# A change to a kernel

A Trainium2 kernel in raw Bass. Each change is traced through the code before it is run; then its result is given, and at the end why.

## The inputs

From the reference program:

~~~python
D_MODEL = 1024
BATCH = 1
SEQ = 1024
DEPTH = 2
DEC_BATCH = 1
DEC_SEQ = 32
PAST_LEN = 1024
CHUNK = 64
QBLOCK = 128
D_MIX = D_MODEL
M_HEADS = 8
M_DK = 64
M_DV = 64
M_WIDTH = M_HEADS * M_DV
A_HEADS = 8
NOPE_DIM = 64
ROPE_DIM = 32
V_DIM = 64
A_WIDTH = A_HEADS * V_DIM
Q_RANK = 256
KV_RANK = 256
ROPE_THETA = 10000.0
D_FF = -(-8 * D_MODEL // (3 * 256)) * 256
RMS_EPS = 1e-6
F_BIAS_INIT = 3.0
ATTN_SCALE = (NOPE_DIM + ROPE_DIM) ** -0.5
IN_SIZES = (M_HEADS * M_DK, M_HEADS * M_DK, M_WIDTH, M_WIDTH, 2 * M_HEADS, Q_RANK, KV_RANK, ROPE_DIM)
D_IN = 2 * M_HEADS * M_DK + 2 * M_WIDTH + 2 * M_HEADS + Q_RANK + KV_RANK + ROPE_DIM
kernel_name = "hymba_mlstm_mla_streaming_step"
_drawn_inputs = setup_inputs
def setup_inputs(seed: int = 0) -> dict:
    key = jax.random.key(seed)
    ks = jax.random.split(key, 24)
    f32 = jnp.float32
    def nrm(k, shape, scale):
        return jax.random.normal(k, shape, f32) * scale
    def gain(k, shape):
        return 1.0 + 0.05 * jax.random.normal(k, shape, f32)
    b_gates = jnp.concatenate([nrm(ks[8], (DEPTH, M_HEADS), 0.1),
                               F_BIAS_INIT + nrm(ks[9], (DEPTH, M_HEADS), 0.5)], axis=-1)
    return {
        "x_prompt": nrm(ks[0], (BATCH, SEQ, D_MODEL), 1.0),
        "x_sample": nrm(ks[1], (DEC_BATCH, DEC_SEQ, D_MODEL), 1.0),
        "cache_ckv": nrm(ks[2], (DEPTH, DEC_BATCH, PAST_LEN, KV_RANK), 1.0),
        "cache_krope": nrm(ks[3], (DEPTH, DEC_BATCH, PAST_LEN, ROPE_DIM), 1.0),
        "state_mlstm_C": nrm(ks[4], (DEPTH, DEC_BATCH, M_HEADS, M_DK, M_DV), 0.5),
        "state_mlstm_n": nrm(ks[5], (DEPTH, DEC_BATCH, M_HEADS, M_DK), 0.5),
        "state_mlstm_m": nrm(ks[6], (DEPTH, DEC_BATCH, M_HEADS), 1.0),
        "g_pre_mix": gain(ks[10], (DEPTH, D_MODEL)),
        "g_post_mix": gain(ks[11], (DEPTH, D_MODEL)),
        "g_pre_ffn": gain(ks[12], (DEPTH, D_MODEL)),
        "g_post_ffn": gain(ks[13], (DEPTH, D_MODEL)),
        "w_in": nrm(ks[7], (DEPTH, D_MODEL, D_IN), D_MODEL ** -0.5),
        "b_gates": b_gates,
        "g_mlstm_head": gain(ks[14], (DEPTH, M_WIDTH)),
        "g_q_norm": gain(ks[15], (DEPTH, Q_RANK)),
        "w_uq": nrm(ks[16], (DEPTH, Q_RANK, A_HEADS * (NOPE_DIM + ROPE_DIM)), Q_RANK ** -0.5),
        "g_kv_norm": gain(ks[17], (DEPTH, KV_RANK)),
        "w_ukv": nrm(ks[18], (DEPTH, KV_RANK, A_HEADS * (NOPE_DIM + V_DIM)), KV_RANK ** -0.5),
        "w_out": nrm(ks[19], (DEPTH, D_MIX, D_MODEL), D_MIX ** -0.5),
        "w_ffn_in": nrm(ks[20], (DEPTH, D_MODEL, 2 * D_FF), D_MODEL ** -0.5),
        "w_ffn_out": nrm(ks[21], (DEPTH, D_FF, D_MODEL), D_FF ** -0.5),
    }
def setup_inputs(seed=0):
    import zlib
    import numpy as np
    out = dict(_drawn_inputs(seed))
    spreads = {}
    factors = {'g_q_norm': 4.183}
    for name, (base, spread) in spreads.items():
        noise = np.random.default_rng([zlib.crc32(name.encode()), seed]).standard_normal(out[name].shape)
        drawn = base * np.exp(spread * noise) if base else spread * noise
        out[name] = jnp.asarray(drawn.astype(out[name].dtype))
    for name, factor in factors.items():
        out[name] = (out[name] * factor).astype(out[name].dtype)
    return out
~~~

## The kernel

This version passes the check below. Parts that the changes do not touch are left out, as marked.

~~~python
from contextlib import ExitStack
import concourse.bass as bass
from concourse import mybir
F32 = mybir.dt.float32
F32R = mybir.dt.float32r
ALU = mybir.AluOpType
ACT = mybir.ActivationFunctionType
AX = mybir.AxisListType.X
P = 128
D = 1024
KT = D // P
SEQ, DEC, PAST = 1024, 32, 1024
T = SEQ + DEC
NG = 3
TG = T // NG
LAYERS = 2
HEADS, HD = 8, 64
PAIRS = HEADS // 2
ROPE = 32
RANK = 256
# ... lines 21 to 23 left out
CH = 9
TP = CH * P
CG = 3
KEYS = T + PAST
HB = HD + 1
SLAB = 1024
BANK = 512
# ... lines 31 to 46 left out
NORMS = 6
# ... lines 48 to 61 left out
STAGES = ("q", "kv0", "kv1", "v", "sample", "max0", "max1", "max2", "max3", "mrow", "turn", "out")
def encoder_step(nc, a, o):
    with ExitStack() as ctx:
        def sb(name, cols, dt=F32, rows=P):
            return ctx.enter_context(nc.sbuf_tensor(name, [rows, cols], dt))
        def sem(name):
            return ctx.enter_context(nc.semaphore(name))
        X = sb("residual", KT * T)
        Y = sb("branch", KT * T)
        HH, HL = sb("act_hi", KT * T, F32R), sb("act_lo", KT * T, F32R)
        RH, RL = sb("small_hi", 3 * SLAB + 64, F32R), sb("small_lo", 3 * SLAB + 64, F32R)
        RAW = sb("slab_raw", 2 * SLAB)
        SH, SL = sb("slab_hi", 2 * SLAB, F32R), sb("slab_lo", 2 * SLAB, F32R)
        W2 = sb("work", 2 * T)
        SS = sb("sum_squares", T)
        RS = sb("rstd", T)
        N4 = sb("gates_by_token", CH * 32)
        UROW = sb("b_minus_m", TP, rows=8)
        IDN = sb("identity", P)
        ONES = sb("ones", P)
        CM = sb("causal", P)
        CONST = sb("constants", 2)
# ... lines 84 to 86 left out
        GC = sb("gain_latent", LAYERS * 4)
        BG = sb("gate_bias", LAYERS * 3, rows=8)
        SEL = sb("pair_select", PAIRS * P, rows=8)
        DEC_ALL = sb("decay_by_pair", PAIRS * CH)
        SMALL = sb("small", 64)
        PS = ctx.enter_context(nc.psum_tensor("acc", [P, 8 * BANK], F32))
        x_spill = nc.dram_tensor("x_spill", [P, KT * T], F32, kind="Internal").ap()
        def bank(b, w, rows=(0, P), off=0):
            return PS[rows[0]:rows[1], b * BANK + off:b * BANK + off + w]
        def pset(s, rows=(0, P)):
            return PS[rows[0]:rows[1], 3 * s * BANK:3 * (s + 1) * BANK].rearrange("p (n c) -> p n c", n=3)[:, :, 0:TG]
        def by(ap, n):
            return ap.rearrange("p (n c) -> p n c", n=n)
# ... lines 100 to 105 left out
        def yt(k):
            return Y[:, k * T:(k + 1) * T]
        QT, KTT, VT, OM = X[:, 0:TP], X[:, TP:2 * TP], X[:, 2 * TP:3 * TP], X[:, 3 * TP:3 * TP + T]
# ... lines 109 to 112 left out
        def cs(c, rows=(0, P), cols=(0, 2 * HB)):
            return X[rows[0]:rows[1], C0 + c * 2 * HB + cols[0]:C0 + c * 2 * HB + cols[1]]
        def gt(i, c0=0, c1=TP):
            return X[0:8, i * TP + c0:i * TP + c1]
        G4 = 5 * TP
        QTS = (QT, Y[:, 4 * T:4 * T + TP])
        KTS = (KTT, Y[:, 4 * T + TP:4 * T + 2 * TP])
# ... lines 120 to 125 stand in the diff
        VO, PO = SEQ, 2 * SEQ
        QF, VTF, VS = 0, T, T + KEYS
        PF = VS + 17 * HD
        KRF, TRIG = 5280, 7360
        CACHE = 4 * T
        KRRAW = 7 * T
        KH, KL = (HH[:, KTO:KTO + SEQ], SH[:, SLAB:2 * SLAB]), (HL[:, KTO:KTO + SEQ], SL[:, SLAB:2 * SLAB])
        QH, QL = (RH[:, 0:SEQ], HH[:, KTO + SEQ:KTO + 2 * SEQ]), (RL[:, 0:SEQ], HL[:, KTO + SEQ:KTO + 2 * SEQ])
        KF = X[:, KRF:KRF + KEYS]
        PTS = RS[:, 0:9 * DEC]
# ... lines 136 to 141 left out
        tile_done = sem("tile_done")
        emptied = [sem("set_emptied0"), sem("set_emptied1")]
# ... lines 144 to 146 left out
        csq_ready, csq_added = sem("csq_ready"), sem("csq_added")
        ms_ready, rs_ready = sem("ms_ready"), sem("rs_ready")
# ... lines 149 to 153 left out
        state_loaded, state_stored, states_ready = sem("state_loaded"), sem("state_stored"), sem("states_ready")
        kv_turned, vx_ready, kw_ready, upd_ready = sem("kv_turned"), sem("vx_ready"), sem("kw_ready"), sem("upd_ready")
        um_ready, u_ready, dm_ready, pt_ready = sem("um_ready"), sem("u_ready"), sem("dm_ready"), sem("pt_ready")
        st_ready, w_ready, num_ready = sem("st_ready"), sem("w_ready"), sem("num_ready")
        ms_head, rr_ready, hn_ready, ht_ready = sem("ms_head"), sem("rr_ready"), sem("hn_ready"), sem("ht_ready")
        mout_done = sem("mout_done")
# ... lines 160 to 166 stand in the diff
        qhi_ready, khi_ready, vt_ready, kf_ready = sem("qhi_ready"), sem("khi_ready"), sem("vt_ready"), sem("kf_ready")
        q_split, k_split = sem("q_split"), sem("k_split")
        v_turned, v_staged, vhi_ready, v_ready = sem("v_turned"), sem("v_staged"), sem("vhi_ready"), sem("v_ready")
# ... lines 170 to 184 left out
        def _(sp):
# ... lines 186 to 190 left out
            def slab(l, slot, use, source):
                sp.wait_ge(raw_free[slot], l * RAW_USES[slot] + use + 1)
                dst = RAW[:, slot * SLAB:(slot + 1) * SLAB]
                if len(source.shape) == 4:
                    dst, source = dst.rearrange("p (k c) -> p k c", k=KT), source.rearrange("l p k c -> (l p) k c")
                sp.dma_start(dst, source).then_inc(raw_landed[slot], 16)
            with sp.Fori(0, LAYERS) as l:
                one = bass.ds(l, 1)
                sp.wait_ge(raw_free[0], l * RAW_USES[0] + 1)
                g = RAW[:, 0:SLAB].rearrange("p (k c) -> p k c", k=KT)
                for dst, src, n in ((0, COL_G, 8), (32, COL_G + 8, 8), (64, COL_KR, 32), (96, COL_KR + 16, 16), (112, COL_KR, 16)):
                    sp.dma_start(g[:, :, dst:dst + n], w_in[one, :, :, src:src + n].rearrange("l p k c -> (l p) k c")).then_inc(gate_raw_landed, 16)
# ... lines 203 to 241 left out
        def _(pool):
# ... lines 243 to 245 left out
            def split(l, slot, use, landed, count, to=None, to_use=None):
                to, to_use = (slot, use) if to is None else (to, to_use)
                pool.wait_ge(landed, count)
# ... lines 249 to 253 left out
                pool.tensor_tensor(lo, raw, hi, ALU.subtract).then_inc(slab_ready[to], 1)
# ... lines 255 to 258 left out
            def before_norm(l, i):
# ... lines 260 to 265 left out
                for k in LO_POOL:
                    pool.wait_ge(hi_ready, (l * 2 + i) * KT + k + 1)
                    pool.tensor_tensor(HL[:, k * T:(k + 1) * T], yt(k), HH[:, k * T:(k + 1) * T], ALU.subtract).then_inc(h_ready_pool, 1)
            with pool.Fori(0, LAYERS) as l:
# ... lines 270 to 278 left out
                def lo_parts(p, h):
                    hd = (l * PAIRS + p) * 2 + h
                    pool.wait_ge(qhi_ready, hd + 1)
                    pool.tensor_tensor(QL[h][0:96], X[0:96, QF:QF + SEQ], QH[h][0:96], ALU.subtract).then_inc(q_split, 1)
                    pool.wait_ge(khi_ready, hd + 1)
                    pool.tensor_tensor(KL[h][0:64], KF[0:64, 0:SEQ], KH[h][0:64], ALU.subtract).then_inc(k_split, 1)
# ... lines 285 to 290 stand in the diff
                pool.memset(RL[:, VO:VO + SEQ].bitcast(F32), 0.0)
                pool.drain()
                for i in range(2):
                    for rows, value in ((KH, 1.0), (KL, 0.0), (QL, 0.0)):
                        pool.memset(rows[i][96:97].bitcast(F32), value)
# ... lines 296 to 317 left out
        def _(pe):
# ... lines 319 to 326 left out
            def product_step(l, slot, slot_use, s, set_use, k, frees=()):
# ... lines 328 to 332 left out
                for n in range(NG):
# ... lines 334 to 338 left out
                    pe.matmul(out, wl, HH[:, x], start=False, stop=False)
                    mm = pe.matmul(out, wh, HL[:, x], start=False, stop=k == KT - 1)
# ... lines 341 to 347 left out
            def h_tile(l, i):
                def wait(k):
                    if k in LO_POOL:
                        pe.wait_ge(h_ready_pool, (l * 2 + i) * len(LO_POOL) + LO_POOL.index(k) + 1)
# ... lines 352 to 361 stand in the diff
                w = P if c < CH - 1 else DEC
                pe.wait_ge(x_loaded[c // 2], 16)
                if c >= 4:
                    pe.wait_ge(in_taken, c - 3)
                for k in range(KT):
                    src = Y[:, c * D + k * P:c * D + (k + 1) * P] if c < CH - 1 else W2[0:DEC, k * P:(k + 1) * P]
                    mm = pe.transpose(bank(2 * (c % 4), w, off=k * P), src, IDN[0:w, 0:w])
                mm.then_inc(in_turned, 1)
            pe.wait_ge(in_taken, CH)
            with pe.Fori(0, LAYERS) as l:
                mean_square(l, 0, sq_added, l * SUMS + SUMS_OF[1])
# ... lines 373 to 381 left out
                def fill(p, a, b):
                    for t in range(a, b):
                        i, k = t // KT, t % KT
                        mm = product_step(l, i % 2, SLOT_PAIRS[i % 2] + 2 * p + i // 2, 0, SET_PAIRS + 4 * p + i, k,
                                          frees=(1 - i % 2,) if i else ())
                        if k == KT - 1:
                            mm.then_inc(tile_done, 1)
                def mlstm(p, par, free_last=True):
# ... lines 390 to 393 left out
                    last = slice((CH - 1) * P, CH * P)
# ... lines 395 to 397 left out
                    pe.transpose(bank(7, P, off=P), KTS[par][:, last], IDN[:, :]).then_inc(kv_turned, 1)
# ... lines 399 to 416 left out
                    for g in range(3):
# ... lines 418 to 443 left out
                        fill(p + 1, f + 4, f + 8)
                        pe.wait_ge(hn_ready, n + 1)
                        for c in range(CG):
                            mm = pe.transpose(bank(6, P, off=c * P), HBUF[:, c * P:(c + 1) * P], IDN[:, :])
                        mm.then_inc(ht_ready, 1)
                    fill(p + 1, 30, 32)
# ... lines 450 to 452 left out
                fill(0, 0, 4 * KT)
# ... lines 454 to 456 left out
                    mlstm(2 * i + 1, 1)
                    mlstm(2 * i + 2, 0)
# ... lines 459 to 488 stand in the diff
                        if h == 0:
                            wait_slab(l, 0, SLOT_HEADS[0] + p)
                        pe.wait_ge(attn_out, hd + 1)
                        for n in range(NG):
                            for k in range(2):
                                w = slice(k * 512 + h * 256, k * 512 + h * 256 + P)
                                x = slice(CQ + k * T + n * TG, CQ + k * T + (n + 1) * TG)
                                mm = three(bank(n, TG), SH[:, w], SL[:, w], HH[:, x], HL[:, x], k == 0, k == 1)
# ... lines 497 to 540 left out
                    elif stage == "turn":
# ... lines 542 to 549 left out
                        pe.transpose(bank(0, DEC, (0, DEC), 8 * DEC), SS[0:DEC, 0:DEC], IDN[0:DEC, 0:DEC]).then_inc(ss_turned, 1)
# ... lines 551 to 563 left out
                def attend(p, h, np, nh):
# ... lines 565 to 569 left out
                    for b in range(NB + 2):
# ... lines 571 to 577 left out
                        if b >= 2:
# ... lines 579 to 581 left out
                            par = (b - 2) % 2 * BANK
                            v, pr = slice(VO + kt * P, VO + (kt + 1) * P), slice(PO + par, PO + par + w)
# ... lines 584 to 587 left out
                            first, last = kt == 0, kt == (3 if q0 < 512 else 7)
                            pe.matmul(out, RH[:, v], RH[:, pr], start=first, stop=False)
                            pe.matmul(out, RL[:, v], RH[:, pr], start=False, stop=False)
                            pe.matmul(out, RH[:, v], RL[:, pr], start=False, stop=last).then_inc(pv_done, 1)
# ... lines 592 to 601 stand in the diff
                with pe.Fori(0, PAIRS - 1) as p:
                    attend(p, 1, p + 1, 0)
                    attend(p + 1, 0, p + 1, 1)
# ... lines 605 to 610 left out
                mean_square(l, 3, sq_added, l * SUMS + SUMS_OF[2])
                mean_square(l, 4, sq_added, l * SUMS + SUMS_OF[3])
# ... lines 613 to 651 left out
            pe.wait_ge(x_ready, (LAYERS + 1) * KT)
            for c in range(CH):
                w = P if c < CH - 1 else DEC
                if c >= 4:
                    pe.wait_ge(out_staged, c - 3)
                for k in range(KT):
                    mm = pe.transpose(bank(2 * (c % 4), P, (0, w), k * P), X[:, k * T + c * P:k * T + c * P + w], IDN[:, :])
                mm.then_inc(out_turned, 1)
        @block.scalar
        def _(act):
            def square(l, i, k, src):
                act.activation(W2[:, (k % 2) * T:(k % 2 + 1) * T], src, ACT.Square).then_inc(sq_ready, 1)
            def squares_of_x(l, i, ready):
                for k in range(KT):
                    act.wait_ge(ready, l * KT + k + 1)
# ... lines 667 to 677 stand in the diff
                    act.activation(HH[:, k * T:(k + 1) * T], yt(k), ACT.Copy).then_inc(hi_ready, 1)
            act.dma_start(IDN[:, :], a["identity"]).then_inc(const_loaded, 16)
            act.dma_start(CM[:, :], a["causal"]).then_inc(const_loaded, 16)
            act.dma_start(BM[:, :], a["pair_mask"]).then_inc(const_loaded, 16)
            act.dma_start(SEL[:, :], a["pair_select"]).then_inc(const_loaded, 16)
            act.dma_start(CONST[:, :], a["constants"]).then_inc(const_loaded, 16)
            for c in range(0, CH - 1, 2):
                act.dma_start(Y[:, c * D:(c + 2) * D].rearrange("p (c d) -> p c d", c=2),
                              a["x_prompt"][0, c * P:(c + 2) * P, :].rearrange("(c p) d -> p c d", p=P)).then_inc(x_loaded[c // 2], 16)
            act.dma_start(W2[0:DEC, 0:D], a["x_sample"][0, :, :]).then_inc(x_loaded[4], 16)
            with nc.allow_non_contiguous_dma("gains, once"):
                for i, name in enumerate(("g_pre_mix", "g_post_mix", "g_pre_ffn", "g_post_ffn")):
                    for j in range(LAYERS):
# ... lines 691 to 705 left out
                act.dma_start(ONES[:, :], a["ones"]).then_inc(const_loaded, 16)
                act.dma_start(SMALL[:, :], a["zeros"]).then_inc(const_loaded, 16)
            act.wait_ge(const_loaded, CONSTS)
            with act.Fori(0, LAYERS) as l:
                one = bass.ds(l, 1)
# ... lines 711 to 718 left out
                act.activation(gt(3, 0, T), gt(3, 0, T), ACT.Ln, bias=CONST[0:8, 1:2]).then_inc(softplus_ready, 1)
# ... lines 720 to 725 left out
                with nc.allow_non_contiguous_dma("last m of each head"):
                    act.dma_start(o["m_prompt"][one, 0, :].rearrange("l h -> h l"), SMALL[0:8, 7:8], allow_slow_non_contiguous=True).then_inc(m_stored, 16)
                    act.dma_start(o["m_sample"][one, 0, :].rearrange("l h -> h l"), SMALL[0:8, 8:9], allow_slow_non_contiguous=True).then_inc(m_stored, 16)
                def fill(p, par, a, b):
                    for i in range(a // KT, b // KT):
                        act.wait_ge(tile_done, l * TILES + TILE_PAIRS + 4 * p + i + 1)
                        if isinstance(p, int) and p == PAIRS:
                            dst, func, scale = X[:, i * T:(i + 1) * T], ACT.Copy, 1.0
                        else:
                            dst, func, scale = ((QTS[par], ACT.Copy, 1.0), (KTS[par], ACT.Copy, HD ** -0.5), (VT, ACT.Copy, 1.0),
                                                (OMS[par], ACT.Sigmoid, 1.0))[i]
                        act.activation(by(dst[:, 0:T], 3), pset(0), func, scale=scale).then_inc(emptied[0], 1)
                def mlstm(p, par):
# ... lines 739 to 744 left out
                    act.activation(vx[:, 0:CH - 1], PS[:, 3 * BANK:5 * BANK].rearrange("p (c h e) -> p c h e", c=CH - 1, h=2), ACT.Copy).then_inc(vx_ready, 1)
                    act.wait_ge(state_stored, u * 128 + 16)
# ... lines 747 to 752 left out
                    def exps(g):
                        act.wait_ge(dm_ready, u * 3 + g + 1)
                        for h in range(2):
                            for c in range(CG):
                                q = PTG[g % 2][:, (3 * h + c) * P:(3 * h + c + 1) * P]
                                j = (g * CG + c) * 32 + 24 + h
                                bias = N4[:, j + 2 * p:j + 2 * p + 1] if isinstance(p, int) else N4[:, bass.ds(j + 2 * p, 1)]
                                e = act.activation(q, q, ACT.Exp, bias=bias)
                        e.then_inc(pt_ready, 1)
                    exps(0)
                    for g in range(3):
                        n = u * 3 + g
                        f = 6 + 8 * g
                        fill(p + 1, 1 - par, f, f + 4)
                        if g < 2:
                            exps(g + 1)
                        act.wait_ge(ms_head, n + 1)
                        act.activation(SMALL[:, 48:54], SMALL[:, 48:54], ACT.Ln, bias=CONST[:, 0:1], scale=1.0 / HD)
# ... lines 771 to 776 stand in the diff
                            act.dma_start(o[cn][one, 0, bass.ds(2 * p + h, 1), :, :].rearrange("l h d e -> (l h d) e"), cs(c, r, (j, j + HD)))\
# ... lines 778 to 784 stand in the diff
                    mlstm(2 * i + 1, 1)
                    mlstm(2 * i + 2, 0)
                mlstm(PAIRS - 1, 1)
                act.wait_ge(mout_done, (l + 1) * PAIRS * 3 + 1)
                act.dma_start(Y[:, CACHE:CACHE + 2048].rearrange("p (t c) -> p t c", t=8),
                              a["cache_ckv"][one, 0, :, :].rearrange("l (t p) c -> p (l t) c", p=P)).then_inc(cache_loaded, 16)
# ... lines 791 to 825 stand in the diff
                        act.wait_ge(q_proj, hd + 1)
                        act.wait_ge(q_split, hd)
                        act.activation(by(X[0:64, QF:QF + T], 3), pset(0, (0, 64)), ACT.Copy).then_inc(qnope_ready, 1)
                        act.wait_ge(qf_ready, hd + 1)
                        act.activation(QH[h][0:96], X[0:96, QF:QF + SEQ], ACT.Copy).then_inc(qhi_ready, 1)
                    elif stage in ("kv0", "kv1"):
                        r = int(stage[2])
                        n = 3 - r
                        act.wait_ge(kv_proj, hd * 2 + r + 1)
                        act.activation(by(X[64:128, VTF + r * 1248:VTF + r * 1248 + n * 416], n),
                                       by(PS[64:128, 0:n * BANK], n)[:, :, 0:416], ACT.Copy).then_inc(vt_ready, 1)
                        if r == 0:
                            act.wait_ge(kf_ready, hd * 2 + 1)
                            act.activation(KH[h][0:64], KF[0:64, 0:SEQ], ACT.Copy).then_inc(khi_ready, 1)
                    elif stage == "sample":
                        act.wait_ge(ss_max, hd + 1)
                        act.activation(by(SS[0:DEC, :], 3), pset(0, (0, DEC)), ACT.Exp, bias=SMALL[0:DEC, 21:22], scale=SCALE,
                                       accum_out=SMALL[0:DEC, 22:23]).then_inc(ss_exp, 1)
                    elif stage == "mrow":
                        act.wait_ge(mrow_turned, hd + 1)
                        act.activation(QH[h][96:97], PS[0:1, BANK:BANK + SEQ], ACT.Copy, scale=-1.0).then_inc(mrow_ready, 1)
                def finish(p, h):
# ... lines 848 to 850 left out
                    act.activation(W2[0:64, 0:SEQ], W2[0:64, 0:SEQ], ACT.Exp, scale=-1.0).then_inc(rden_ready, 1)
                def attend(p, h, np, nh):
                    hd = (l * PAIRS + p) * 2 + h
                    for b in range(NB + 2):
                        if b < NB:
# ... lines 856 to 861 left out
                            act.activation(X[:, f], bank(3 + b % 3, w), ACT.Exp, scale=SCALE).then_inc(p_exp, 1)
# ... lines 863 to 865 left out
                            act.activation(RH[:, PO + b % 2 * BANK:PO + b % 2 * BANK + w], X[:, f], ACT.Copy).then_inc(p_hi, 1)
                            if b == 0:
# ... lines 868 to 872 left out
                                act.activation(RH[:, VO:VO + SEQ].rearrange("p (t c) -> p t c", t=8)[:, :, 0:HD],
                                               by(X[:, VS:VS + 8 * HD], 8), ACT.Copy).then_inc(vhi_ready, 1)
                        if np is not None:
# ... lines 876 to 882 stand in the diff
                with act.Fori(0, PAIRS - 1) as p:
                    attend(p, 1, p + 1, 0)
# ... lines 885 to 890 left out
                for k in range(KT):
                    act.activation(HH[:, k * T:(k + 1) * T], yt(k), ACT.Copy).then_inc(mix_hi, 1)
                with act.Fori(0, KT // 2) as m:
                    for i in range(2):
                        act.wait_ge(emptied[i], l * SET_USES[i] + SET_OUT[i] + m + 2)
                        act.wait_ge(sq_added, l * SUMS + SUMS_OF[1] + 2 * m + i - 1)
                        square(l, 1, i, Y[:, bass.ds((2 * m + i) * T, T)])
# ... lines 898 to 902 left out
                act.activation(by(W2[:, 0:T], 3), pset(0), ACT.Silu).then_inc(emptied[0], 1)
                with act.Fori(0, FG - 1) as g:
# ... lines 905 to 907 left out
                    act.activation(by(W2[:, T:2 * T], 3), pset(0), ACT.Silu).then_inc(emptied[0], 1)
                    act.wait_ge(tile_done, base + 5)
                    act.activation(by(W2[:, 0:T], 3), pset(0), ACT.Silu).then_inc(emptied[0], 1)
                act.wait_ge(tile_done, l * TILES + TILE_FFN + 12 * (FG - 1) + 3)
                act.wait_ge(ff_ready, (l * FG + FG - 1) * 2 + 1)
                act.activation(by(W2[:, T:2 * T], 3), pset(0), ACT.Silu).then_inc(emptied[0], 1)
# ... lines 914 to 919 left out
                rstd(l, 5, D)
            for c in range(CH):
                act.wait_ge(out_staged, c + 1)
                if c < CH - 1:
                    act.dma_start(o["y_prompt"][0, c * P:(c + 1) * P, :], Y[:, c * D:(c + 1) * D]).then_inc(out_stored, 16)
                else:
                    act.dma_start(o["y_sample"][0, :, :], W2[0:DEC, 0:D]).then_inc(out_stored, 16)
# ... lines 927 to 933 stand in the diff
                dve.drain()
                dve.wait_ge(sq_ready, (l * 4 + i) * KT + k + 1)
                dve.tensor_tensor(SS[:, :], SS[:, :], W2[:, n * T:(n + 1) * T], ALU.add).then_inc(sq_added, 1)
            def normed(l, i, norm):
                dve.wait_ge(rs_ready, l * NORMS + norm + 1)
                gain = 0 if i == 0 else 2
                def lo(k):
                    if k in LO_DVE:
                        dve.wait_ge(hi_ready, l * 2 * KT + i * KT + k + 1)
                        dve.tensor_tensor(HL[:, k * T:(k + 1) * T], yt(k), HH[:, k * T:(k + 1) * T], ALU.subtract).then_inc(h_ready, 1)
                for k in range(KT):
                    dve.scalar_tensor_tensor(out=yt(k), in0=xt(k),
                                             scalar=GN[:, bass.ds((l * 4 + gain) * KT + k, 1)], in1=RS[:, :], op0=ALU.mult, op1=ALU.mult)\
# ... lines 947 to 950 left out
            def residual(l, norm, gain, signal):
                dve.wait_ge(rs_ready, l * NORMS + norm + 1)
                for k in range(KT):
# ... lines 954 to 956 left out
                    dve.tensor_tensor(xt(k), xt(k), yt(k), ALU.add).then_inc(signal, 1)
            for s in range(2):
                dve.memset(SH[:, s * SLAB:(s + 1) * SLAB].bitcast(F32), 0.0).then_inc(slab_free[s], 1)
                dve.memset(RS[:, 32 + 8 * s:40 + 8 * s], 0.0).then_inc(emptied[s], 1)
            dve.memset(RH[:, 2 * T:2 * T + SLAB].bitcast(F32), 0.0).then_inc(slab_free[2], 1)
            dve.memset(RS[:, 0:8], 0.0).then_inc(mout_done, 1)
            dve.memset(RS[:, 8:16], 0.0).then_inc(attn_out, 1)
            dve.memset(RS[:, 16:24], 0.0).then_inc(state_stored, 16)
# ... lines 965 to 971 left out
            dve.memset(RS[:, 24:32], 0.0).then_inc(x_ready, KT)
            with dve.Fori(0, LAYERS) as l:
                normed(l, 0, 0)
                bias = lambda i: BG[:, bass.ds(l * 3 + i, 1)]
# ... lines 976 to 1030 left out
                def mlstm(p, par):
                    u = l * PAIRS + p
                    ds = lambda start, n: slice(start, start + n) if isinstance(p, int) else bass.ds(start, n)
# ... lines 1034 to 1059 left out
                    def chain(c0, c1):
                        for c in range(c0, c1):
                            src, dst = (c, c + 1) if c < CH - 1 else (10, 9)
# ... lines 1063 to 1070 left out
                    for g in range(3):
# ... lines 1072 to 1098 left out
                        dve.tensor_tensor(SQ, HBUF, HBUF, ALU.mult)
                        dve.drain()
                        dve.tensor_reduce(SMALL[:, 48:54], SQ.rearrange("p (c e) -> p c e", c=6), AX, ALU.add).then_inc(ms_head, 1)
                        dve.wait_ge(rr_ready, n + 1)
                        dve.tensor_tensor(c6(HBUF), c6(HBUF), wide(SMALL[:, 48:54]), ALU.mult).then_inc(hn_ready, 1)
                        dve.wait_ge(ht_ready, n + 1)
                        w = 384 if g < 2 else 256 + DEC
                        dve.scalar_tensor_tensor(out=Y[:, ds(p * T + g * 384, w)], in0=bank(6, w), scalar=GM[:, bass.ds(l * PAIRS + p, 1)],
                                                 in1=OMS[par][:, g * 384:g * 384 + w], op0=ALU.mult, op1=ALU.mult).then_inc(mout_done, 1)
                mlstm(0, 0)
                with dve.Fori(0, PAIRS // 2 - 1) as i:
                    mlstm(2 * i + 1, 1)
                    mlstm(2 * i + 2, 0)
                mlstm(PAIRS - 1, 1)
# ... lines 1113 to 1153 stand in the diff
                        dve.wait_ge(q_proj, hd + 1)
                        dve.tensor_tensor(by(W2[64:128, T:2 * T], 3), pset(0, (64, 128)), by(X[64:128, TRIG:TRIG + T], 3), ALU.mult)
                        dve.drain()
                        dve.wait_ge(q_split, hd)
                        dve.wait_ge(qnope_ready, hd + 1)
                        dve.tensor_tensor(X[64:96, QF:QF + T], W2[64:96, T:2 * T], W2[96:128, T:2 * T], ALU.add).then_inc(qf_ready, 1)
                    elif stage in ("kv0", "kv1"):
# ... lines 1161 to 1165 left out
                        dve.tensor_copy(by(KF[0:64, r * 1248:r * 1248 + n * 416], n), by(PS[0:64, 0:n * BANK], n)[:, :, 0:416]).then_inc(kf_ready, 1)
                    elif stage == "v":
# ... lines 1168 to 1170 left out
                        dve.tensor_copy(X[0:DEC, VS + 16 * HD:VS + 17 * HD], PS[0:DEC, 16 * HD:17 * HD]).then_inc(v_staged, 1)
                    elif stage == "sample":
# ... lines 1173 to 1175 left out
                        dve.tensor_scalar(SMALL[0:DEC, 21:22], SMALL[0:DEC, 20:21], -SCALE, None, ALU.mult).then_inc(ss_max, 1)
                    elif stage[:3] == "max":
                        if stage == "max0":
# ... lines 1179 to 1181 left out
                            dve.tensor_scalar(SS[0:DEC, :], SS[0:DEC, :], SMALL[0:DEC, 23:24], None, ALU.mult).then_inc(ss_probs, 1)
                        for j in range(3 * int(stage[3]), 3 * int(stage[3]) + 3):
# ... lines 1184 to 1190 left out
                            dve.tensor_reduce(SMALL[:, col:col + 1], PS[:, base:base + w], AX, ALU.max).then_inc(smax_taken, 1)
                        if stage == "max3":
# ... lines 1193 to 1195 left out
                            dve.tensor_tensor(SMALL[64:128, 0:8], SMALL[64:128, 0:8], SMALL[64:128, 10:18], ALU.max).then_inc(max_ready, 1)
                    elif stage == "turn":
                        dve.wait_ge(ss_turned, hd + 1)
                        dve.tensor_copy(PTS[:, 0:8 * DEC], bank(0, 8 * DEC))
                        dve.tensor_copy(PTS[0:DEC, 8 * DEC:9 * DEC], bank(0, DEC, (0, DEC), 8 * DEC)).then_inc(ss_pt, 1)
                    elif stage == "out":
                        dve.wait_ge(ss_pv, hd + 1)
                        dve.tensor_copy(Y[64 * h:64 * h + 64, bass.ds((4 + p) * T + SEQ, DEC)], bank(0, DEC, (0, HD), 9 * DEC)).then_inc(attn_out, 1)
                def finish(p, h):
# ... lines 1205 to 1207 left out
                    dve.tensor_tensor(out, PS[0:64, 6 * BANK:8 * BANK], W2[0:64, 0:SEQ], ALU.mult).then_inc(prompt_out, 1)
                def attend(p, h, np, nh):
                    hd = (l * PAIRS + p) * 2 + h
                    v8 = lambda t: t[:, VO:VO + SEQ].rearrange("p (t c) -> p t c", t=8)[:, :, 0:HD]
                    for b in range(NB + 2):
                        if b < NB:
# ... lines 1214 to 1222 left out
                            dve.tensor_tensor(RL[:, r], X[:, f], RH[:, r], ALU.subtract).then_inc(p_ready, 1)
                            if b == 0:
# ... lines 1225 to 1227 left out
                                    finish(p - 1, 1)
                                dve.wait_ge(vhi_ready, hd + 1)
                                dve.tensor_tensor(v8(RL), by(X[:, VS:VS + 8 * HD], 8), v8(RH), ALU.subtract).then_inc(v_ready, 1)
# ... lines 1231 to 1239 stand in the diff
                with dve.Fori(0, PAIRS - 1) as p:
                    attend(p, 1, p + 1, 0)
# ... lines 1242 to 1244 left out
                for k in range(KT):
                    dve.wait_ge(mix_hi, l * KT + k + 1)
                    dve.tensor_tensor(HL[:, k * T:(k + 1) * T], yt(k), HH[:, k * T:(k + 1) * T], ALU.subtract).then_inc(mix_ready, 1)
                dve.memset(SS[:, :], 0.0)
                dve.drain()
                with dve.Fori(0, KT // 2) as m:
                    for i in range(2):
                        dve.wait_ge(tile_done, l * TILES + TILE_OUT + 2 * m + i + 1)
                        dve.tensor_copy(by(Y[:, bass.ds((2 * m + i) * T, T)], 3), pset(i)).then_inc(emptied[i], 1)
# ... lines 1254 to 1262 left out
                def inner(g, j, tile, gate_emptied):
# ... lines 1264 to 1266 left out
                    dve.tensor_tensor(by(W2[:, w], 3), pset(1), by(W2[:, w], 3), ALU.mult).then_inc(emptied[1], 1)
# ... lines 1268 to 1270 left out
                    dve.tensor_tensor(RL[:, f], W2[:, w], RH[:, f], ALU.subtract).then_inc(ff_ready, 1)
                def outer(tile, s0, last=False):
                    for m in range(KT):
                        s = (s0 + m) % 2
                        dve.wait_ge(tile_done, tile + m + 1)
                        dve.tensor_tensor(by(yt(m), 3), pset(s), by(yt(m), 3), ALU.add).then_inc(emptied[s], 1)
# ... lines 1277 to 1292 left out
            for c in range(CH):
# ... lines 1294 to 1296 left out
                dst = Y[:, c * D:(c + 1) * D] if c < CH - 1 else W2[0:DEC, 0:D]
# ... lines 1298 to 1345 left out
~~~

## The check

Each version is built for the chip and then run in the instruction-level simulator with its race detector on. The run must end, and the outputs must be finite and agree with the reference within bounds. A version can fail by a data race, a semaphore race, a deadlock, NaN or inf, wrong values, a read of memory that it has not written, or a refusal by the build. The simulator fills memory that was never written with NaN and refuses most reads of bytes that still belong to an earlier tile.

## Change 1, to the kernel above

~~~diff
--- before.py
+++ after.py
@@ -120,6 +120,9 @@
         OMS = (OM, RS)
         PTG = (W2[:, 0:6 * P], Y[:, 4 * T + 2 * TP:4 * T + 2 * TP + 6 * P])
         WT = W2[:, 6 * P:12 * P]
+        LSQ = (W2[:, 0:T], W2[:, T:2 * T]), (X[:, 4 * T:5 * T], RS[:, :])
+        LSUM = SS, X[:, 4 * T:5 * T]
+        LRS = RS, W2[:, 0:T]
         T1, UM = W2[:, 12 * P:12 * P + 3 * 2 * HB], Y[0:8, 7 * T:7 * T + 6 * P]
         HBUF, SQ = SS[:, 0:3 * P], SS[:, 3 * P:6 * P]
         CQ, CKV, KTO = 0, 2 * T, 2 * T + 2 * KEYS
@@ -160,7 +163,7 @@
         trig_loaded, cache_loaded = sem("trig_loaded"), sem("cache_loaded")
         lat_scaled, lat_hi, lat_ready = sem("lat_scaled"), sem("lat_hi"), sem("lat_ready")
         cache_turned, cache_hi, cache_lo = sem("cache_turned"), sem("cache_hi"), sem("cache_lo")
-        kr_turned, kr_full, krope_hi, keys_ready = sem("kr_turned"), sem("kr_full"), sem("krope_hi"), sem("keys_ready")
+        kr_mul, kr_turned, kr_full, krope_hi, keys_ready = sem("kr_mul"), sem("kr_turned"), sem("kr_full"), sem("krope_hi"), sem("keys_ready")
         nat_turned, nat_staged = sem("nat_turned"), sem("nat_staged")
         nat_stored = sem("nat_stored")
         q_proj, kv_proj, qnope_ready, qf_ready = sem("q_proj"), sem("kv_proj"), sem("qnope_ready"), sem("qf_ready")
@@ -285,6 +288,9 @@
                 head_slab(0)
                 pool.wait_ge(cache_loaded, (l + 1) * 32)
                 pool.wait_ge(tile_done, l * TILES + TILE_OUT)
+                pool.wait_ge(trig_loaded, (l + 1) * 16)
+                pool.wait_ge(csq_added, l * 2 + 1)
+                pool.tensor_tensor(W2[64:128, T:2 * T], Y[64:128, KRRAW:KRRAW + T], X[64:128, TRIG:TRIG + T], ALU.mult).then_inc(kr_mul, 1)
                 ones = ONES[:, 0:1].broadcast_to([P, SEQ])
                 pool.tensor_tensor(RH[:, VO:VO + SEQ], ones, ones, ALU.mult)
                 pool.drain()
@@ -352,10 +358,10 @@
                     else:
                         pe.wait_ge(h_ready, (l * 2 + i) * len(LO_DVE) + LO_DVE.index(k) + 1)
                 return wait
-            def mean_square(l, i, summed, count):
+            def mean_square(l, i, summed, count, total=SS):
                 pe.wait_ge(summed, count)
                 for n in range(NG):
-                    mm = pe.matmul(bank(n, TG), ONES[:, :], SS[:, n * TG:(n + 1) * TG], start=True, stop=True)
+                    mm = pe.matmul(bank(n, TG), ONES[:, :], total[:, n * TG:(n + 1) * TG], start=True, stop=True)
                 mm.then_inc(ms_ready, 1)
             pe.wait_ge(const_loaded, CONSTS)
             for c in range(CH):
@@ -459,30 +465,30 @@
                 mlstm(PAIRS - 1, 1, free_last=False)
                 pe.wait_ge(mout_done, l * PAIRS * 3 + PAIRS * 3 + 1)
                 mean_square(l, 1, csq_added, l * 2 + 1)
-                mean_square(l, 2, csq_added, l * 2 + 2)
                 pe.wait_ge(cache_loaded, (l + 1) * 32)
                 for kt in range(2):
                     for t in range(8):
                         mm = pe.transpose(PS[:, 3 * BANK + (kt * 8 + t) * P:3 * BANK + (kt * 8 + t + 1) * P],
                                           Y[:, CACHE + t * 256 + kt * P:CACHE + t * 256 + (kt + 1) * P], IDN[:, :])
                 mm.then_inc(cache_turned, 1)
+                pe.wait_ge(rs_ready, l * NORMS + 2)
+                mean_square(l, 2, csq_added, l * 2 + 2, LSUM[1])
                 pe.wait_ge(rs_ready, l * NORMS + 3)
                 for t in range(8):
                     mm = pe.transpose(PS[0:ROPE, t * P:(t + 1) * P], Y[:, CACHE + 2048 + t * ROPE:CACHE + 2048 + (t + 1) * ROPE], IDN[:, :])
                 mm.then_inc(kr_turned, 1)
-                pe.wait_ge(kr_full, l + 1)
-                pe.wait_ge(lat_scaled, l * 4 + 4)
-                pe.wait_ge(cache_lo, l + 1)
-                for c in range(CH):
-                    w = P if c < CH - 1 else DEC
-                    n = l * CH + c
-                    b = (0, 1, 2, 7)[c % 4]
-                    if c >= 4:
-                        pe.wait_ge(nat_staged, n - 3)
-                    for j in range(2):
-                        pe.transpose(bank(b, P, (0, w), j * P), X[:, (2 + j) * T + c * P:(2 + j) * T + c * P + w], IDN[:, :])
-                    pe.transpose(bank(b, ROPE, (0, w), 2 * P), X[64:96, KRF + c * P:KRF + c * P + w], IDN[64:96, 64:96])\
-                        .then_inc(nat_turned, 1)
+                def natural_rows():
+                    pe.wait_ge(lat_scaled, l * 4 + 4)
+                    pe.wait_ge(cache_lo, l + 1)
+                    for c in range(CH):
+                        w = P if c < CH - 1 else DEC
+                        b = 3 + c % 5
+                        if c >= 5:
+                            pe.wait_ge(nat_staged, l * CH + c - 4)
+                        for j in range(2):
+                            pe.transpose(bank(b, P, (0, w), j * P), X[:, (2 + j) * T + c * P:(2 + j) * T + c * P + w], IDN[:, :])
+                        pe.transpose(bank(b, ROPE, (0, w), 2 * P), X[64:96, KRF + c * P:KRF + c * P + w], IDN[64:96, 64:96])\
+                            .then_inc(nat_turned, 1)
                 def prepare(p, h, stage):
                     hd = (l * PAIRS + p) * 2 + h
                     if stage == "q":
@@ -592,10 +598,16 @@
                         if np is not None:
                             for stage in PREPARE.get(b, ()):
                                 prepare(np, nh, stage)
-                pe.wait_ge(keys_ready, l + 1)
+                pe.wait_ge(kr_full, l + 1)
+                pe.wait_ge(lat_ready, l * 4 + 2)
+                prepare(0, 0, "q")
+                natural_rows()
                 pe.wait_ge(lat_ready, l * 4 + 4)
-                pe.wait_ge(nat_staged, l * CH + CH)
-                for stage in STAGES:
+                for stage in STAGES[1:]:
+                    if stage == "v":
+                        pe.wait_ge(nat_staged, l * CH + CH)
+                    if stage == "max0":
+                        pe.wait_ge(keys_ready, l + 1)
                     prepare(0, 0, stage)
                 pe.wait_ge(rows_set, l + 1)
                 attend(0, 0, 0, 1)
@@ -667,11 +679,11 @@
                     if k >= 2:
                         act.wait_ge(sq_added, l * SUMS + SUMS_OF[i] + max(k - 2, 1))
                     square(l, i, k, xt(k))
-            def rstd(l, i, width):
+            def rstd(l, i, width, out=RS):
                 act.wait_ge(ms_ready, l * NORMS + i + 1)
-                act.activation(by(RS[:, :], 3), pset(0), ACT.Ln, bias=CONST[:, 0:1], scale=1.0 / width)
+                act.activation(by(out[:, 0:T], 3), pset(0), ACT.Ln, bias=CONST[:, 0:1], scale=1.0 / width)
                 act.drain()
-                act.activation(RS[:, :], RS[:, :], ACT.Exp, scale=-0.5).then_inc(rs_ready, 1)
+                act.activation(out[:, 0:T], out[:, 0:T], ACT.Exp, scale=-0.5).then_inc(rs_ready, 1)
             def hi_of_h(l, i):
                 for k in range(KT):
                     act.wait_ge(scaled, l * 2 * KT + i * KT + k + 1)
@@ -771,6 +783,7 @@
                         act.drain()
                         act.activation(SMALL[:, 48:54], SMALL[:, 48:54], ACT.Exp, scale=-0.5).then_inc(rr_ready, 1)
                         fill(p + 1, 1 - par, f + 4, f + 8)
+                    fill(p + 1, 1 - par, 30, 32)
                     for i, (cn, nn, c) in enumerate((("C_prompt", "n_prompt", 8), ("C_sample", "n_sample", 9))):
                         for h in range(2):
                             r, j = (64 * h, 64 * h + 64), HB * h
@@ -778,7 +791,6 @@
                                .then_inc(state_stored, 16)
                             act.dma_start(o[nn][one, 0, bass.ds(2 * p + h, 1), :].rearrange("l h d -> (l h d)").unsqueeze(1), cs(c, r, (j + HD, j + HB)))\
                                .then_inc(state_stored, 16)
-                    fill(p + 1, 1 - par, 30, 32)
                 fill(0, 0, 0, 4 * KT)
                 mlstm(0, 0)
                 with act.Fori(0, PAIRS // 2 - 1) as i:
@@ -791,35 +803,36 @@
                 act.dma_start(Y[:, CACHE + 2048:CACHE + 2304].rearrange("p (t c) -> p t c", t=8),
                               a["cache_krope"][one, 0, :, :].rearrange("l (t p) c -> p (l t) c", p=P)).then_inc(cache_loaded, 16)
                 for i in range(2):
-                    if i == 1:
-                        act.wait_ge(csq_added, l * 2 + 1)
                     for j in range(2):
-                        act.activation(W2[:, j * T:(j + 1) * T], X[:, (2 * i + j) * T:(2 * i + j + 1) * T], ACT.Square).then_inc(csq_ready, 1)
-                    if i == 1:
-                        act.wait_ge(lat_scaled, l * 4 + 2)
-                    rstd(l, 1 + i, RANK)
+                        act.activation(LSQ[i][j], X[:, (2 * i + j) * T:(2 * i + j + 1) * T], ACT.Square).then_inc(csq_ready, 1)
+                act.wait_ge(state_stored, (l + 1) * PAIRS * 128 + 16)
+                act.dma_start(X[64:128, TRIG:TRIG + T], a["trig"]).then_inc(trig_loaded, 16)
+                act.wait_ge(csq_added, l * 2 + 2)
+                for i in range(2):
+                    rstd(l, 1 + i, RANK, LRS[i])
                     for j in range(2):
                         act.wait_ge(lat_scaled, l * 4 + 2 * i + j + 1)
                         dst = CQ + j * T if i == 0 else CKV + j * KEYS
                         act.activation(HH[:, dst:dst + T], X[:, (2 * i + j) * T:(2 * i + j + 1) * T], ACT.Copy).then_inc(lat_hi, 1)
-                act.wait_ge(state_stored, (l + 1) * PAIRS * 128 + 16)
-                act.dma_start(X[64:128, TRIG:TRIG + T], a["trig"]).then_inc(trig_loaded, 16)
                 act.wait_ge(cache_turned, l + 1)
                 act.activation(HH[:, CKV:CKV + 2 * KEYS].rearrange("p (k c) -> p k c", k=2)[:, :, T:KEYS],
                                by(PS[:, 3 * BANK:3 * BANK + 2048], 2), ACT.Copy).then_inc(cache_hi, 1)
                 act.wait_ge(kr_full, l + 1)
                 act.activation(KH[0][64:96], KF[64:96, 0:SEQ], ACT.Copy)
                 act.activation(KH[1][64:96], KF[64:96, 0:SEQ], ACT.Copy).then_inc(krope_hi, 1)
-                for c in range(CH):
-                    n = l * CH + c
-                    act.wait_ge(nat_staged, n + 1)
-                    st = CACHE + c * 288
-                    if c < CH - 1:
-                        act.dma_start(o["new_ckv_prompt"][one, 0, c * P:(c + 1) * P, :].rearrange("l t c -> (l t) c"), Y[:, st:st + 256]).then_inc(nat_stored, 16)
-                        act.dma_start(o["new_krope_prompt"][one, 0, c * P:(c + 1) * P, :].rearrange("l t c -> (l t) c"), Y[:, st + 256:st + 288]).then_inc(nat_stored, 16)
-                    else:
-                        act.dma_start(o["new_ckv_sample"][one, 0, :, :].rearrange("l t c -> (l t) c"), Y[0:DEC, st:st + 256]).then_inc(nat_stored, 16)
-                        act.dma_start(o["new_krope_sample"][one, 0, :, :].rearrange("l t c -> (l t) c"), Y[0:DEC, st + 256:st + 288]).then_inc(nat_stored, 16)
+                def natural_rows():
+                    for c in range(CH):
+                        w = P if c < CH - 1 else DEC
+                        st = CACHE + c * 288
+                        act.wait_ge(nat_turned, l * CH + c + 1)
+                        act.activation(Y[0:w, st:st + 288], bank(3 + c % 5, 288, (0, w)), ACT.Copy).then_inc(nat_staged, 1)
+                    act.wait_ge(nat_staged, (l + 1) * CH)
+                    rows = Y[:, CACHE:CACHE + (CH - 1) * 288].rearrange("p (c e) -> p c e", c=CH - 1)
+                    last = CACHE + (CH - 1) * 288
+                    act.dma_start(o["new_ckv_prompt"][one, 0, :, :].rearrange("l (c t) e -> t (l c) e", t=P), rows[:, :, 0:RANK]).then_inc(nat_stored, 16)
+                    act.dma_start(o["new_krope_prompt"][one, 0, :, :].rearrange("l (c t) e -> t (l c) e", t=P), rows[:, :, RANK:288]).then_inc(nat_stored, 16)
+                    act.dma_start(o["new_ckv_sample"][one, 0, :, :].rearrange("l t c -> (l t) c"), Y[0:DEC, last:last + RANK]).then_inc(nat_stored, 16)
+                    act.dma_start(o["new_krope_sample"][one, 0, :, :].rearrange("l t c -> (l t) c"), Y[0:DEC, last + RANK:last + 288]).then_inc(nat_stored, 16)
                 def prepare(p, h, stage):
                     hd = (l * PAIRS + p) * 2 + h
                     if stage == "q":
@@ -876,7 +889,9 @@
                             for stage in PREPARE.get(b, ()):
                                 prepare(np, nh, stage)
                 act.preload_act_table_set("natural_log_exp_and_others")
-                for stage in STAGES:
+                prepare(0, 0, "q")
+                natural_rows()
+                for stage in STAGES[1:]:
                     prepare(0, 0, stage)
                 act.wait_ge(rows_set, l + 1)
                 attend(0, 0, 0, 1)
@@ -927,7 +942,7 @@
             act.wait_ge(out_stored, 16 * CH)
             act.wait_ge(m_stored, 32 * LAYERS)
             act.wait_ge(state_stored, 16 + 128 * PAIRS * LAYERS)
-            act.wait_ge(nat_stored, 32 * CH * LAYERS)
+            act.wait_ge(nat_stored, 64 * LAYERS)
         @block.vector
         def _(dve):
             def add_square(l, i, k, n):
@@ -1113,41 +1128,37 @@
                 dve.wait_ge(state_stored, (l + 1) * PAIRS * 128 + 16)
                 for i in range(2):
                     dve.wait_ge(csq_ready, l * 4 + 2 * i + 2)
-                    if i == 1:
-                        dve.wait_ge(ms_ready, l * NORMS + 2)
-                    dve.tensor_tensor(SS[:, :], W2[:, 0:T], W2[:, T:2 * T], ALU.add).then_inc(csq_added, 1)
+                    dve.tensor_tensor(LSUM[i][:, 0:T], LSQ[i][0], LSQ[i][1], ALU.add).then_inc(csq_added, 1)
+                def scale_latent(i):
                     dve.wait_ge(rs_ready, l * NORMS + 2 + i)
                     for j in range(2):
                         t = X[:, (2 * i + j) * T:(2 * i + j + 1) * T]
-                        dve.scalar_tensor_tensor(out=t, in0=t, scalar=GC[:, bass.ds(l * 4 + 2 * i + j, 1)], in1=RS[:, :],
+                        dve.scalar_tensor_tensor(out=t, in0=t, scalar=GC[:, bass.ds(l * 4 + 2 * i + j, 1)], in1=LRS[i][:, 0:T],
                                                  op0=ALU.mult, op1=ALU.mult).then_inc(lat_scaled, 1)
+                def latent_lo(i):
                     for j in range(2):
-                        t = X[:, (2 * i + j) * T:(2 * i + j + 1) * T]
                         dst = CQ + j * T if i == 0 else CKV + j * KEYS
                         dve.wait_ge(lat_hi, l * 4 + 2 * i + j + 1)
-                        dve.tensor_tensor(HL[:, dst:dst + T], t, HH[:, dst:dst + T], ALU.subtract).then_inc(lat_ready, 1)
-                dve.wait_ge(trig_loaded, (l + 1) * 16)
-                dve.tensor_tensor(X[64:96, KRF:KRF + T], Y[64:96, KRRAW:KRRAW + T], X[64:96, TRIG:TRIG + T], ALU.mult)
-                dve.tensor_tensor(W2[64:96, T:2 * T], Y[96:128, KRRAW:KRRAW + T], X[96:128, TRIG:TRIG + T], ALU.mult)
-                dve.drain()
-                dve.tensor_tensor(X[64:96, KRF:KRF + T], X[64:96, KRF:KRF + T], W2[64:96, T:2 * T], ALU.add)
+                        dve.tensor_tensor(HL[:, dst:dst + T], X[:, (2 * i + j) * T:(2 * i + j + 1) * T], HH[:, dst:dst + T], ALU.subtract)\
+                            .then_inc(lat_ready, 1)
+                scale_latent(0)
+                latent_lo(0)
+                dve.wait_ge(kr_mul, l + 1)
+                dve.tensor_tensor(X[64:96, KRF:KRF + T], W2[64:96, T:2 * T], W2[96:128, T:2 * T], ALU.add)
+                scale_latent(1)
                 dve.wait_ge(kr_turned, l + 1)
                 dve.tensor_copy(X[64:96, KRF + T:KRF + KEYS], PS[0:ROPE, 0:PAST])
                 dve.drain()
                 dve.memset(SMALL[0:8, 60:61], 0.0).then_inc(kr_full, 1)
+                latent_lo(1)
                 dve.wait_ge(cache_hi, l + 1)
                 tail = lambda t: t[:, CKV:CKV + 2 * KEYS].rearrange("p (k c) -> p k c", k=2)[:, :, T:KEYS]
                 dve.tensor_tensor(tail(HL), by(PS[:, 3 * BANK:3 * BANK + 2048], 2), tail(HH), ALU.subtract).then_inc(cache_lo, 1)
-                for c in range(CH):
-                    w = P if c < CH - 1 else DEC
-                    dve.wait_ge(nat_turned, l * CH + c + 1)
-                    st = CACHE + c * 288
-                    dve.tensor_copy(Y[0:w, st:st + 288], bank((0, 1, 2, 7)[c % 4], 288, (0, w))).then_inc(nat_staged, 1)
-                dve.wait_ge(krope_hi, l + 1)
-                for i in range(2):
-                    dve.tensor_tensor(KL[i][64:96], KF[64:96, 0:SEQ], KH[i][64:96], ALU.subtract)
-                dve.drain()
-                dve.memset(SMALL[0:8, 60:61], 0.0).then_inc(keys_ready, 1)
+                def key_constants():
+                    dve.wait_ge(krope_hi, l + 1)
+                    for i in range(2):
+                        k = dve.tensor_tensor(KL[i][64:96], KF[64:96, 0:SEQ], KH[i][64:96], ALU.subtract)
+                    k.then_inc(keys_ready, 1)
                 def prepare(p, h, stage):
                     hd = (l * PAIRS + p) * 2 + h
                     if stage == "q":
@@ -1231,9 +1242,11 @@
                         if np is not None:
                             for stage in PREPARE.get(b, ()):
                                 prepare(np, nh, stage)
-                for stage in STAGES:
+                prepare(0, 0, "q")
+                key_constants()
+                for stage in STAGES[1:]:
                     if stage == "out":
-                        dve.wait_ge(nat_stored, (l + 1) * CH * 32)
+                        dve.wait_ge(nat_stored, (l + 1) * 64)
                     prepare(0, 0, stage)
                 dve.wait_ge(rows_set, l + 1)
                 attend(0, 0, 0, 1)
~~~

### Trace

1. The diff, in order.
- Names: LSQ, LSUM, LRS over W2, X[4T:5T], RS and SS; semaphore kr_mul.
- Pool: a multiply into W2[64:128,T:2T].
- PE: mean_square takes a total; norm 2 follows the cache transposes; natural_rows uses banks 3..7; stage "q" comes first; keys_ready and nat_staged waits move.
- ACT: rstd takes an output; fill(30,32) moves ahead of the state DMAs; four squares are issued together; the trig DMA is earlier; ACT stages the natural rows and issues 4 DMAs.
- DVE: latents split into scale and low parts; the key rope sum changes; keys_ready sits on the last subtract; nat_stored counts become 64 per layer.

2. Addresses. T=1056, KEYS=2080. X[4T:5T] is 4224:5280, after the latents (0:4224) and before KRF=5280. TRIG is 7360:8416. C0 is left out. The state_stored wait directly before the trig DMA is consistent with states reaching past 7360. Eleven state slots take 1430 columns, which would then start above 5930, clear of the square. The printed lines do not place them otherwise.

3. Do the squares overwrite live scratch? ACT passes `act.wait_ge(mout_done, (l + 1) * PAIRS * 3 + 1)` first, so DVE has finished with RS (OMS[1]), HBUF in SS and the W2 work. LSUM[1] is written in place over its own in0, element by element. rstd 1 writes RS only after csq_added l*2+2, when DVE has read LSQ[1][1]. LRS[1]=W2[0:T] was read at csq_added l*2+1. These overwrites are ordered.

4. Norm counts for l=0. Norm 1: ms_ready 2, rs_ready 2. PE then waits rs_ready 2 before reusing banks 0..2, and ACT gives 3 after norm 2. DVE waits 2 and 3. For l=1 these are 8 and 9. PE transposes the cached rope into banks 0,1 after rs_ready 3, and DVE reads it before kr_full. Cache transposes fill banks 3..6. Counts close.

5. Rope. Pool reads Y[64:128,KRRAW..] and TRIG after trig_loaded, and writes W2[64:128,T:2T] after csq_added l*2+1, when its square was consumed. All three operands are SBUF and start at partition 64. DVE waits kr_mul and adds W2[64:96] to W2[96:128]. These inputs start in quadrants 2 and 3; the Trainium skill's VectorE page warns that such an instruction can hang with a later one unless a wait on it, an explicit drain or a held one intervenes. The next DVE operation, the latent scale, starts in quadrant 0 while the last first input started in quadrant 2, so it is held. The hang condition is not met.

6. Stage "q" before the natural rows. PE waits kr_full (banks 0,1 read) and lat_ready l*4+2. ACT's qnope writes X[0:64,0:1056]; DVE's last read of the query latents precedes lat_ready 2, which reaches ACT through q_proj. The transposes read X[2T:4T] and X[64:96,KRF..], neither written by q. Closed.

7. Natural rows. c=0..4 use banks 3,4,5,6,7; c=5 returns to bank 3 after nat_staged l*9+1; c=8 uses bank 6 after l*9+4, the count that covers c=3. Bank 3..6 readers are finished by cache_lo. Each row takes 288 columns of 512. Y spans 4224..6816, short of KRRAW=7392, and its cache source was transposed earlier in PE order. kv0 writes X[64:128,1056..], overlapping the latents from 2112, but ACT reaches it after all nine nat_turned waits.

8. Output DMAs. [128,8,256] meets t=128, l*c=8, e=256; the rope is [128,8,32]. ACT waits nat_staged (l+1)*9 first. Four increments of 16 give 64 per layer, matching both printed waits. The `l (c t) e` form resembles the cache load already present.

9. Cycles? DVE finishes cache_lo before q; ACT gives cache_hi and krope_hi before q; Pool's new waits need only DVE's first sum and the trig DMA. fill(30,32) on PE follows ht_ready and needs no state DMA from ACT. No cycle appears.

10. keys_ready on the second subtract without a drain: the first writes KL[0] on the same engine. The printed "turn" stage signals two DVE copies through the second in the same manner. PE waits before max0, the first use of the split keys in prompt scores. Its body is left out, but the placement fits.

11. The removed waits. Old ACT code had `if i == 1: act.wait_ge(csq_added, l * 2 + 1)` before squaring X[2T:4T]. Did it close something besides W2 reuse? The last mlstm calls fill(PAIRS,...), where ACT writes tile 3 to X[:,3T:4T]. Tile 2's write is covered: its emptied[0] lets PE produce tile 3, whose tile_done ACT awaits. Tile 3 was closed between the i=0 and i=1 squares: its write precedes the i=0 squares, their csq_ready feeds DVE, and csq_added returns to ACT; ahead of that wait, `rstd` with its `ms_ready` wait and its `act.drain()` closed it too.

12. Now none of these stands between tile 3 and its square. After tile 3 ACT issues state DMAs, waits mout_done and squares four tiles, the last reading X[3T:4T]. Could mout_done cover it? The final mout_done follows ht_ready, issued by PE before fill(p+1,30,32), so it does not depend on tile 3 being emptied. No printed drain lies between. The Trainium skill measures stale same-engine reads on VectorE, and on ScalarE an accumulator output read stale, with no semaphore; it says an intervening DVE operation removes the VectorE case. Here three squares intervene, so stale data is unlikely, but a detector that demands observed completion has an unordered write and read. The kernel's own style, `act.drain()` between Ln and Exp and qf_ready carrying qnope_ready back, treats such pairs as needing order.

13. Weighing. Values, counts, banks and shapes agree. The remaining exposure is ACT's tile 3 write against ACT's fourth square, present on every schedule if same-engine completion must be observed. Whether three intervening operations suffice for the detector is not settled on the page. The forecast leans to a data race, with a pass nearly as likely.

Verdict before the run: it fails with a data race (chance of passing: 49 in 100).

### Result

The version failed with a data race.

~~~text
RaceCondition: Single-core race (core 0)
READ(residual) without proper synchronization with prior op WRITE(residual) which is Activation instruction #223, but this READ is only synchronized with Activation instructions through #222.
Prior Instruction I-6538 : ACT Activation wait:S[tile_done]>=R[Activation_tmp_6535] out=[dt.float32@residual_set+3168:[[8448, 128], [1, 1056]]] in=[dt.float32@acc_set:[[4096, 128], [512, 3], [1, 352]], 0, 1, 0] func=ActivationFunctionType.Copy  update:S[set_emptied0]++1
Current Instruction I-6563 : ACT Activation out=[dt.float32@rstd_set:[[1056, 128], [1, 1056]]] in=[dt.float32@residual_set+3168:[[8448, 128], [1, 1056]], 0, 1, 0] func=ActivationFunctionType.Square  update:S[csq_ready]++1
~~~

## Trying a fix

Step 12 found it: WRITE(residual) #223, I-6538, fills tile 3 at residual+3168, which is 3T, and I-6563 is the fourth square reading it, ordered only through #222. An `act.drain()` before the squares supplies the completion, as `rstd` does between Ln and Exp.

~~~diff
--- before.py
+++ after.py
@@ -803,4 +803,5 @@
                 act.dma_start(Y[:, CACHE + 2048:CACHE + 2304].rearrange("p (t c) -> p t c", t=8),
                               a["cache_krope"][one, 0, :, :].rearrange("l (t p) c -> p (l t) c", p=P)).then_inc(cache_loaded, 16)
+                act.drain()
                 for i in range(2):
                     for j in range(2):
~~~

The drain stands after the tile 3 copy and before every square in both layers, so all four latent tiles are complete when read. It changes no semaphore count or address and waits only for ACT's own earlier work, so no cycle arises. The risk is a second race that the first stopped from showing, in the moved natural rows, the early trig load or the reused scratch; the counts recounted there close. Chance of passing: 77 in 100.

The patched version failed with a data race.

~~~text
RaceCondition: Serialization hazard (Pool instruction with Q7 core 0 reading SBUF partitions 64-79 then Pool instruction with Q7 core 4 reading SBUF partitions 64-79): the earlier instruction is Pool instruction #62 and engine Pool is only synchronized with Pool instructions through #61 when the current instruction issues; two Q7 cores both reading, or both writing, the same 16 SBUF partitions at the same time can corrupt data and hang the Pool engine (seen on trn2 hardware). Make the Pool engine wait for the earlier instruction's completion before it issues the current one.
Earlier instruction:
I-667 :  PL TensorTensor wait:S[csq_added]>=R[Pool_tmp_664] out=[dt.float32@work_set+136224:[[2112, 64], [1, 1056]]] in=[dt.float32@branch_set+548064:[[8448, 64], [1, 1056]], dt.float32@residual_set+548032:[[8448, 64], [1, 1056]]] op=AluOpType.mult  update:S[kr_mul]++1
Current instruction:
[cut]
~~~

### A second try, on top of the first

The first cause was right: the residual race is gone, and one it hid now shows. Pool #62, I-667, is the added `kr_mul` multiply on partitions 64 to 127. Cores are counted from the operand's start partition, so core 0 reads 64-79. The current instruction is cut; it is likely the next printed one, `pool.tensor_tensor(RH[:, VO:VO + SEQ], ones, ones, ALU.mult)`, whose partitions start at 0, giving 64-79 to core 4. Only DVE waits for `kr_mul`; Pool itself, synchronized through #61, does not. A Pool wait for `kr_mul` at `l + 1` directly after the multiply supplies the completion before any later full-height instruction. The mirrored hand-over, from full-height slab work before the multiply to its start at 64, rests on left-out lines, so a drain guards it. The printed drain already separates the ones write from the memsets at partition 96.

~~~diff
--- before.py
+++ after.py
@@ -291,5 +291,7 @@
                 pool.wait_ge(trig_loaded, (l + 1) * 16)
                 pool.wait_ge(csq_added, l * 2 + 1)
+                pool.drain()
                 pool.tensor_tensor(W2[64:128, T:2 * T], Y[64:128, KRRAW:KRRAW + T], X[64:128, TRIG:TRIG + T], ALU.mult).then_inc(kr_mul, 1)
+                pool.wait_ge(kr_mul, l + 1)
                 ones = ONES[:, 0:1].broadcast_to([P, SEQ])
                 pool.tensor_tensor(RH[:, VO:VO + SEQ], ones, ones, ALU.mult)
~~~

One increment per layer makes `kr_mul` reach l + 1 exactly when the multiply completes, so core 4 cannot start on 64-79 while core 0 reads it. The next increment follows this wait in Pool's order. Pool waits only on its own finished work, so no cycle is added. Since the run stopped at a Pool instruction early in the head section, later parts of the change remain untested and may hold another race. Chance of passing: 76 in 100.

The patched version passed the check.

The pass confirms that both faults are closed in the simulator; the version was not run on a chip. The ACT drain and the `kr_mul` wait cure them. The second message's current instruction is cut, so that it is the ones fill is read from the printed order, in which the fill directly follows the multiply. The leading `pool.drain()` rests on a guess at left-out lines, and no run tested it alone. It is likely more order than needed: the message already counts Pool as synchronized through #61.

## Why change 1 failed

The rule for the ScalarE pair comes from the first message: a same-engine read needs observed completion of the write. Before the change, the first two squares followed tile 3 on ACT, and the first `rstd`, with its `ms_ready` wait and its drain, and then the `csq_added` wait stood before the fourth square, which reads tile 3.

The second rule comes from the second message: two Q7 cores may not both read, or both write, the same 16 SBUF partitions at the same time, and cores are counted from the operand's start partition. The Trainium skill's GPSIMD page adds that each core starts the next instruction once its own share is done. Before the change these lines had no such pair, because DVE did the rope products and Pool went from its waits straight to the ones fill.

On a chip harm from the ScalarE pair is unlikely, not run: three squares of 1056 columns intervene. The Trainium skill's ScalarE page gives back-to-back ACTIVATEs about 93 ns of overlap. Its page on stale same-engine reads says one intervening operation removes them, though it states this for VectorE. The Pool pair is a real hazard on trn2: no instruction stands between the multiply and the fill, and the message reports it from hardware.

The trace in hindsight. Steps 11 and 12 decided the first fault: step 11 asked what the removed wait had closed and came to tile 3, and step 12 ended at the fourth square. The result settles the doubt in step 13: three intervening squares do not satisfy the detector. The second fault went unseen, so step 13 is false where it calls the tile 3 write the remaining exposure. Step 5 noted that the Pool operands start at partition 64 and tested only the VectorE hang, not which cores the next full-height Pool instruction would use. Step 2's place for the state slots and step 10's order before max0 rested on left-out lines; the patched version keeps both and passed.

To carry over. When a change batches work ahead of waits and drains and removes a semaphore wait that served buffer reuse, list every earlier same-engine write whose completion only these proved, and check each against the reads that now come sooner.
